# A change to a kernel

A Trainium2 kernel in raw Bass. Each change is traced through the code before it is run; then its result is given, and at the end why.

## The inputs

From the reference program:

~~~python
D_MODEL = 1024
BATCH = 1
SEQ = 512
DEPTH = 1
HEAD_DIM = 64
MIX_WIDTH = D_MODEL
A_HEADS = (MIX_WIDTH // 2) // HEAD_DIM
A_KV_HEADS = 2
A_GROUP = A_HEADS // A_KV_HEADS
B_HEADS = (MIX_WIDTH // 2) // HEAD_DIM
WINDOW = 128
BLOCK = 128
D_FF = 4 * D_MODEL
EPS = 1e-6
A_Q_W = A_HEADS * HEAD_DIM
A_KV_W = A_KV_HEADS * HEAD_DIM
B_W = B_HEADS * HEAD_DIM
IN_SPLITS = tuple(np.cumsum([A_Q_W, A_KV_W, A_KV_W, B_W, B_W, B_W]).tolist())
IN_WIDTH = A_Q_W + 2 * A_KV_W + 3 * B_W + B_HEADS
GRID_W = 64
CTX_LEN = 256
MIX_WIDTH_2 = D_MODEL
POOL_WIDTH = MIX_WIDTH_2 // 2
N_POOL_GROUPS = 4
POOL_GROUP_DIM = POOL_WIDTH // N_POOL_GROUPS
POOL_WINDOWS = (2, 4, 8, 16)
ATTN_WIDTH = MIX_WIDTH_2 - POOL_WIDTH
N_HEADS = 8
HEAD_DIM_2 = ATTN_WIDTH // N_HEADS
NA_KH = 8
NA_KW = 16
NA_QB = 16
NA_KB = 32
NA_NCB = GRID_W // NA_QB
D_FF_2 = 4 * D_MODEL
N_MOD = 6
_drawn_inputs = setup_inputs
def setup_inputs(seed=0):
    out = dict(first_inputs(seed))
    for name, value in second_inputs(seed + 1).items():
        if name != "x":
            out[name + "_2"] = value
    return out
def setup_inputs(seed=0):
    import zlib
    import numpy as np
    out = dict(_drawn_inputs(seed))
    spreads = {}
    factors = {'attn_norm_g': 4.817,
     'q_norm_a': 8.0,
     'k_norm_a': 8.0,
     'q_norm_b': 8.0,
     'k_norm_b': 8.0,
     'mlp_norm_g': 3.333,
     'ctx_2': 3.126,
     'b_mod_2': 3.074,
     'g_pre_mix_2': 16.209,
     'g_post_mix_2': 26.472,
     'g_post_mlp_2': 25.096,
     'pool_scale_2': 23.256,
     'rpb_2': 200.0,
     'sink_logits': 60.426,
     'c_ctx_2': 3.772,
     'g_pre_mlp_2': 7.008}
    for name, (base, spread) in spreads.items():
        noise = np.random.default_rng([zlib.crc32(name.encode()), seed]).standard_normal(out[name].shape)
        drawn = base * np.exp(spread * noise) if base else spread * noise
        out[name] = __import__('jax').numpy.asarray(drawn.astype(out[name].dtype))
    for name, factor in factors.items():
        out[name] = (out[name] * factor).astype(out[name].dtype)
    return out
~~~

## The kernel

This version passes the check below. Parts that the changes do not touch are left out, as marked.

~~~python
from contextlib import ExitStack
import numpy as np
import concourse.bass as bass
import concourse.mybir as mybir
F32 = mybir.dt.float32
F32R = mybir.dt.float32r
BF16 = mybir.dt.bfloat16
ALU = mybir.AluOpType
ACT = mybir.ActivationFunctionType
AXX = mybir.AxisListType.X
P = 128
D = 1024
S = 512
CTX = 256
DFF = 4096
HD = 64
NH = 8
KT = D // P
TT = S // P
CT = CTX // P
NC = 512
UK = 2
UQ = KT // UK
NCH = DFF // D
# ... lines 25 to 29 left out
KH, KW = 8, 16
# ... lines 31 to 36 left out
TABLE_MID, TABLE_LEFT, TABLE_RIGHT, TABLES = 0, 1, 9, 17
# ... lines 38 to 43 left out
PHASE = 8
# ... lines 45 to 48 left out
SLAB_MLP2 = SLAB_OUT2 + N_OUT
# ... lines 50 to 55 left out
TILE_MLP2 = TILE_OUT2 + 2 * TT
OUT2_ORDER = ((0, 0), (1, 0), (0, 1), (1, 1), (0, 2), (0, 3), (1, 2), (1, 3))
# ... lines 58 to 73 left out
def freed(g):
    for t0, before in ((TILE_MLP2, 8 * NCH), (TILE_MLP1, 0)):
        if t0 <= g < t0 + 16 * NCH:
            return t0 - before + 8 * ((g - t0) // 16) + max((g - t0) % 16 - 7, 0)
    return g + 1 - (8 * NCH if g >= TILE_MLP1 else 0)
STAT_N1, STAT_N2, STAT_CTX, STAT_N3, STAT_TAIL, STAT_FIN = 0, 4, 8, 10, 14, 22
NT_1, NT_2, NT_CTX, NT_3, NT_4 = 0, 4, 8, 10, 14
# ... lines 81 to 87 left out
MOD_SUM = {t + 4: k for k, t in enumerate(MOD_END)}
# ... lines 89 to 141 left out
class Tally:
    def __init__(self):
        self.n = {}
    def up(self, sem, k=1):
        self.n[sem.name] = self.n.get(sem.name, 0) + k
        return self.n[sem.name]
def build(nc, t, out):
    ctx = ExitStack()
    with ctx:
# ... lines 151 to 163 left out
        K = 1024
# ... lines 165 to 170 left out
        H = region(32)
        ht_hi = at("ht_hi", [P, KT, S], F32R, H)
        ht_lo = at("ht_lo", [P, KT, S], F32R, H + 16 * K)
# ... lines 174 to 186 left out
        A = region(16)
# ... lines 188 to 203 left out
        sub = at("sub", [P, TT, D], F32, A)
        T = region(8)
# ... lines 206 to 211 left out
        relu = [at(f"relu{i}", [P, NC], F32, T + 2 * K * i) for i in range(2)]
# ... lines 213 to 222 left out
        st = place("st", [P, 4, 32], F32)
        half_sq = place("half_sq", [P, TT], F32)
# ... lines 225 to 244 left out
        E = top[0]
# ... lines 246 to 264 left out
        fin_gate = at("fin_gate", [P, D], F32, E)
# ... lines 266 to 270 left out
        gp = [ps(f"gemm{i}") for i in range(4)]
        aux = [ps(f"aux{i}") for i in range(4)]
# ... lines 273 to 278 left out
        def sem(name):
            sems[name] = ctx.enter_context(nc.semaphore(name))
            return sems[name]
        x_loaded = [sem(f"x_loaded{m}") for m in range(TT)]
        ident_loaded = sem("ident_loaded")
        gain1_loaded, gain2_loaded = sem("gain1_loaded"), sem("gain2_loaded")
        heads_loaded, vec_loaded = sem("heads_loaded"), sem("vec_loaded")
        alibi_loaded, negsel_loaded = sem("alibi_loaded"), sem("negsel_loaded")
        mod_loaded, cmod_loaded, shift_loaded = sem("mod_loaded"), sem("cmod_loaded"), sem("shift_loaded")
        cx_loaded = [sem(f"cx_loaded{m}") for m in range(CT)]
        rpb_loaded, pool_loaded = sem("rpb_loaded"), sem("pool_loaded")
        rpb_again = [sem(f"rpb_again{j}") for j in range(NH // 2)]
        gate_loaded, tail_loaded, fin_loaded = sem("gate_loaded"), sem("tail_loaded"), sem("fin_loaded")
        v_shifted, out_stored = sem("v_shifted"), sem("out_stored")
        raw_loaded = [sem(f"raw_loaded{q}") for q in range(UQ)]
        hi_split, unit_split = sem("hi_split"), sem("unit_split")
        gemm_done, gemm_free = sem("gemm_done"), sem("gemm_free")
        ones_ready = sem("ones_ready")
        ssq_done, ms_done, ln_done, rs0_done, rs_done = (sem(n) for n in (
            "ssq_done", "ms_done", "ln_done", "rs0_done", "rs_done"))
        xr_step, xr_ready = sem("xr_step"), sem("xr_ready")
        xr_turned, xt_hi_done, xt_lo_done = sem("xr_turned"), sem("xt_hi_done"), sem("xt_lo_done")
        hsq_done, hms_done, hln_done, hrs0_done, hrs_done = (sem(n) for n in (
            "hsq_done", "hms_done", "hln_done", "hrs0_done", "hrs_done"))
        qn_turned, qk_stored = sem("qn_turned"), sem("qk_stored")
        row_ready, gain_spread, gain_copied, first_half, gain_copied_act = (sem(n) for n in (
            "row_ready", "gain_spread", "gain_copied", "first_half", "gain_copied_act"))
        v_copied, k_scaled, f_turned, f_step, f_act = (sem(n) for n in (
            "v_copied", "k_scaled", "f_turned", "f_step", "f_act"))
        c_ready, mix_scaled = sem("c_ready"), sem("mix_scaled")
        score_done, bias_added, max_done, exp_done = (sem(n) for n in (
            "score_done", "bias_added", "max_done", "exp_done"))
        rden_spread, rden_read, turn_read_act = sem("rden_spread"), sem("rden_read"), sem("turn_read_act")
        turned, turn_read, turn_hi, pv_done, rden_done, heads_out = (sem(n) for n in (
            "turned", "turn_read", "turn_hi", "pv_done", "rden_done", "heads_out"))
        mix_turned, mix_read = sem("mix_turned"), sem("mix_read")
        relu_done, hid_ready, hid_hi, hid_lo = (sem(n) for n in ("relu_done", "hid_ready", "hid_hi", "hid_lo"))
        silu_step, silu_act, wm_used, mod_summed, mod_rowed = (sem(n) for n in (
            "silu_step", "silu_act", "wm_used", "mod_summed", "mod_rowed"))
        mod_hi_done, mod_split = sem("mod_hi_done"), sem("mod_split")
        wm_loaded = [sem(f"wm_loaded{i}") for i in range(3)]
        b_loaded, mod_stored = ([sem(f"{n}{i}") for i in range(3)] for n in ("b_loaded", "mod_stored"))
# ... lines 321 to 326 stand in the diff
            off = table * RPB_LEN + RPB_LEN - 1 - (RPAD + h * RPH * RW + (KH - 1) * RW + RUN - 1) + 8 * b
            src = bass.AP(tensor=t["rpb"].tensor, offset=off,
                          ap=[[RW, GR], [1 + (RPB_LEN if table else 0), 8], [1, RUN]])
            return rpb_run[64 * b:64 * b + 64, h, :], src
        root0 = st[:, 3, STAT_N1:STAT_N1 + 1]
        def late_root(m):
            return {"scale": root0} if m == 0 else {}
        @block_fn(nc, ctx, "sync")
        def _(sp):
# ... lines 336 to 340 left out
            def unit(q, src, width, wait):
                if wait is not None:
# ... lines 343 to 346 left out
            def slab(s, w, c0, width):
                for q in range(UQ):
                    wait = 4 * (s - 1) + q + 1 if s else None
                    unit(q, rows(w, 0, q)[:, :, c0:c0 + width], width, wait)
# ... lines 351 to 354 left out
            for s, (c0, width) in enumerate(IN1_COLS):
                if s == 1:
# ... lines 357 to 375 left out
                    for q in range(UQ):
# ... lines 377 to 380 left out
                        sp.dma_start(raw[q][:, :, 0:256], src[:, :, c0:c0 + 256]).then_inc(raw_loaded[q], 16)
# ... lines 382 to 388 left out
            def mlp(s0, up, down):
                with sp.Fori(0, NCH) as i:
                    for a in range(2):
                        for q in range(UQ):
                            src = rows(up, 0, q)[:, :, bass.ds(i * D + a * NC, NC)]
                            unit(q, src, NC, i * 16 + (4 * (s0 + a - 1) + q + 1))
                    down_r = down.rearrange("(c u k p) n -> c u p k n", c=NCH, k=UK, p=P)
                    for a in range(2):
                        for q in range(UQ):
                            src = down_r[bass.ds(i, 1), q, :, :, a * NC:(a + 1) * NC]
                            src = src.rearrange("o p k n -> (o p) k n")
                            unit(q, src, NC, i * 16 + (4 * (s0 + a + 1) + q + 1))
# ... lines 401 to 412 left out
            for m in range(TT):
                for c0, c1 in FIN_PIECES[m]:
                    stored += 1
                    sp.wait_ge(fin_step, stored)
                    sp.dma_start(out[m * P:(m + 1) * P, c0:c1], x[:, m, c0:c1]).then_inc(out_stored, 16)
            sp.wait_ge(out_stored, 16 * stored)
        @block_fn(nc, ctx, "gpsimd")
        def _(pool):
# ... lines 421 to 425 left out
            pool.wait_ge(gemm_done, slab_end(SLAB_OUT2 - 1))
            last, w = SLAB_OUT2 + 1, (SLAB_OUT2 + 1) % 2
            for q in range(UQ):
                pool.wait_ge(raw_loaded[q], 16 * (last + 2))
                ks = slice(UK * q, UK * (q + 1))
                pool.tensor_copy(w_hi[w][:, ks, :], raw[q][:]).then_inc(hi_split, 1)
                pool.wait_ge(hi_split, 4 * last + q + 1)
# ... lines 433 to 444 left out
        def _(act):
            tally = Tally()
            def did(ins, s):
                ins.then_inc(s, 1)
                act.wait_ge(s, tally.up(s))
# ... lines 450 to 455 left out
            def high(s, q, width=NC, loaded=None, free=None):
                act.wait_ge(raw_loaded[q], loaded)
                if free is not None:
                    act.wait_ge(gemm_done, free)
# ... lines 460 to 465 left out
            def squares(ready, src, dst):
                if ready is not None:
                    act.wait_ge(*ready)
                did(act.activation(junk[:, 0:src.shape[-1]], src, ACT.Square, accum_out=dst), ssq_done)
# ... lines 470 to 476 left out
            def xt_high(n, cols, permute=False, dst=None, halves=range(2)):
                for half in halves:
                    act.wait_ge(xr_turned, 2 * n + half + 1)
# ... lines 480 to 504 left out
            def head_squares(g):
                heads = 2 if g < PHASE and FIRST[g][0] else NH
                act.wait_ge(gemm_done, g + 1)
# ... lines 508 to 566 left out
            def mix_high(kind, n):
# ... lines 568 to 571 left out
                act.wait_ge(gemm_done, TILE_OUT1)
# ... lines 573 to 582 left out
            def spread_rden(n):
# ... lines 584 to 587 left out
                cols = slice(8 * (b % 2), 8 * (b % 2) + 8)
# ... lines 589 to 602 left out
            for h in range(HALVES1):
# ... lines 604 to 630 left out
                if h in NORM2_TURN:
                    m, half = NORM2_TURN[h]
# ... lines 633 to 651 left out
            def mlp(s0, t0, up0, mod, last_down):
                def split(c, i):
                    s, q = s0 + c // 4 + 1, c % 4
                    act.wait_ge(raw_loaded[q], i * 64 + arrived(s))
                    act.wait_ge(gemm_done, i * 16 + slab_end(s - 2))
                    act.activation(w_hi[s % 2][:, UK * q:UK * (q + 1), :], raw[q][:, :, :],
                                   ACT.Copy).then_inc(hi_split, 1)
                def squared_relu(c, i):
                    act.wait_ge(gemm_done, i * 16 + (t0 + c + 1))
                    if c >= 2:
                        act.wait_ge(hid_ready, i * 8 + (up0 + c - 1))
                        act.wait_ge(hid_hi, i * 8 + (up0 + c - 1))
                    act.activation(relu[c % 2][:], gp[(t0 + c) % 4][:], ACT.Relu).then_inc(relu_done, 1)
                    act.wait_ge(relu_done, i * 8 + (up0 + c + 1))
                    act.activation(ht_hi[:, c, :], relu[c % 2][:], ACT.Square).then_inc(hid_hi, 1)
                    if c >= 2:
                        act.wait_ge(hid_lo, i * 8 + (up0 + c - 1))
                    act.activation(hid[c % 2][:], relu[c % 2][:], ACT.Square).then_inc(hid_ready, 1)
                def up(i, mod):
                    for c in range(4):
                        split(c, i)
                    for c in range(8):
                        if c in (4, 5):
                            split(2 * c - 4, i)
                            split(2 * c - 3, i)
                        squared_relu(c, i)
                        if mod:
                            modulation(16 * i + c)
                    act.wait_ge(hid_ready, i * 8 + (up0 + 8))
                    act.wait_ge(hid_hi, i * 8 + (up0 + 8))
                def chunk(i, mod):
                    up(i, mod)
                    for c in range(8, 16):
                        split(c, i)
                        if mod:
                            modulation(16 * i + c)
                chunk(0, mod)
                if mod:
                    for i in range(1, NCH - 1):
                        chunk(i, mod)
                else:
                    with act.Fori(1, NCH - 1) as i:
                        chunk(i, mod)
                up(NCH - 1, mod)
                last_down(lambda c: split(c, NCH - 1))
            def modulation(t_):
# ... lines 698 to 707 left out
                if t_ in MOD_SPLIT:
                    k = MOD_SPLIT[t_]
                    act.wait_ge(wm_used, GATE_CREDIT + KT * (k + 1))
# ... lines 711 to 722 left out
            def mod(j, k):
# ... lines 724 to 729 left out
            def norms_of_block_2(split):
                act.wait_ge(hid_lo, 8 * NCH)
# ... lines 732 to 766 left out
            t0, e0, v0, b0 = TURNED1, U1_UNITS, U1_UNITS, 2 * TT
            def copy_odd(p):
                act.wait_ge(turned, t0 + 2 * p + 2)
# ... lines 770 to 773 left out
            def exp_2(i):
                act.wait_ge(max_done, e0 + i + 1)
                if i >= 2:
                    act.wait_ge(turned, t0 + i - 1)
# ... lines 778 to 786 left out
            act.wait_ge(gemm_free, freed(TILE_OUT2 - 1))
            load(v_odd[0:64, :, :], v_2[64:P, 0:TT - 1, :], v_shifted)
            load(v_odd[64:P, :, :], v_2[0:64, 1:TT, :], v_shifted)
            for s in range(2, STEPS2):
# ... lines 791 to 793 left out
                for n in ends(s, 1):
# ... lines 795 to 797 left out
                    cols = slice(8 * (n % 2), 8 * (n % 2) + 8)
# ... lines 799 to 806 left out
                for n in ends(s, 2):
# ... lines 808 to 810 left out
                    did(act.activation(rden_t2[:], aux[3][:], ACT.Copy), rden_read)
# ... lines 812 to 815 left out
            load(mlp_scale[:], mod(0, 4), tail_loaded)
            load(mlp_shift[:], mod(0, 3), tail_loaded)
            load(mlp_gain2[:], spread(t["g_pre_mlp"]), tail_loaded)
            for e, (j, m) in enumerate(OUT2_ORDER):
                g = TILE_OUT2 + e
                k = STAT_TAIL + 2 * m
                if e == 5:
                    xt_high(NT_4, 0)
                if e == 6:
                    for q in range(UQ):
                        high_of(SLAB_MLP2, q)
                squares((gemm_done, g + 1), gp[g % 4][:], (st[:, 0, k:k + 1], half_sq[:, m:m + 1])[j])
                if j:
                    first_root(k)
                    if m == 2:
                        xt_high(NT_4 + 1, 1)
                    stat(k + 1, (tail_step, 2 * (m + 1)), x[:, m, :])
            xt_high(NT_4 + 2, 2)
            xt_high(NT_4 + 3, 3)
            load(fin_gate[:], mod(0, 5), fin_loaded)
            load(fin_gain[:], spread(t["g_post_mlp"]), fin_loaded)
            def last_norm(split):
                last = TILE_MLP2 + 16 * NCH - 2 * TT
                for c in range(8, 12):
                    split(c)
                    m = c - 8
# ... lines 842 to 848 stand in the diff
        def _(pe):
            def passes(bank, lhs, rhs, last_k=None, mid=None, ks=range(KT), mid_k=KT // 2):
                for k in ks:
                    if k == mid_k and mid is not None:
                        mid()
                    if k == KT - 1 and last_k is not None:
                        pe.wait_ge(*last_k)
                    (lh, ll), (rh, rl) = lhs(k), rhs(k)
                    pe.matmul(bank, lh, rh, start=(k == 0), stop=False)
                    pe.matmul(bank, lh, rl, start=False, stop=False)
                    mm = pe.matmul(bank, ll, rh, start=False, stop=(k == KT - 1))
                return mm
            def product(g, bank, lhs, rhs, n, wait_free=True, mid=None, mid_k=KT // 2):
                if wait_free:
                    pe.wait_ge(gemm_free, freed(g - 4))
                passes(bank[:, 0:n], lhs, rhs, mid=mid, mid_k=mid_k).then_inc(gemm_done, 1)
            def early_and_late(nt, col, banks, early, late, wait_bank, turns, permute=False, turn_k=KT // 2):
                pe.wait_ge(xt_lo_done, 2 * (nt + 2))
                for j in range(4):
                    wait_bank(j)
                    mid = (lambda: turn_rows(nt + turns[j], permute)) if j in turns else None
                    passes(early(banks[j]), col(j), lambda k: (early(xt_hi[:, k, :]), early(xt_lo[:, k, :])),
                           mid=mid, mid_k=turn_k)
                pe.wait_ge(xt_lo_done, 2 * (nt + TT))
                for j in range(4):
                    passes(late(banks[j]), col(j), lambda k: (late(xt_hi[:, k, :]), late(xt_lo[:, k, :]))
                           ).then_inc(gemm_done, 1)
            def tokens(hi, lo, m):
                return lambda k: (hi[:, k, m * P:(m + 1) * P], lo[:, k, m * P:(m + 1) * P])
            def all_tokens(hi, lo, n=S):
                return lambda k: (hi[:, k, 0:n], lo[:, k, 0:n])
            def w_cols(s, n=NC, c0=0):
                return lambda k: (w_hi[slot(s)][:, k, c0:c0 + n], w_lo[slot(s)][:, k, c0:c0 + n])
            def turn_half(n, half, permute=False):
# ... lines 883 to 907 left out
            def first_product():
# ... lines 909 to 937 left out
                rows_lo((6, 7)).then_inc(gemm_done, 1)
            def split_ready(s):
                pe.wait_ge(unit_split, 4 * (s + 1))
            def turn_heads(u):
                pe.wait_ge(gemm_free, u + 1)
# ... lines 943 to 948 left out
                bank = aux[u % 4 if u < PHASE else 3]
# ... lines 950 to 960 left out
            for g, (s, m) in list(enumerate(FIRST))[1:]:
# ... lines 962 to 965 left out
                product(g, gp[g % 4], tokens(xt_hi, xt_lo, m), w_cols(s, KV_W if s == 1 else NC),
                        KV_W if s == 1 else NC, wait_free=g >= 4, mid=lambda: between(g),
                        mid_k=2 if g < TT - 1 else KT // 2)
            def part_product(g, k0, k1):
                s, m = g // 4, g % 4
                if k0 == 0:
                    if g < PHASE + 2:
                        pe.wait_ge(gemm_free, g - 1)
                    elif g == PHASE + 2:
                        pe.wait_ge(qk_stored, 7)
                    else:
                        pe.wait_ge(gemm_free, g - 2)
# ... lines 978 to 981 left out
                if k1 == KT - 1:
                    mm.then_inc(gemm_done, 1)
# ... lines 984 to 989 left out
            def scores(p):
# ... lines 991 to 993 left out
                if p == 0:
                    pe.wait_ge(gemm_free, 6)
# ... lines 996 to 1003 left out
                bank = [gp[score_bank(2 * p + e)] for e in range(2)]
# ... lines 1005 to 1015 left out
                else:
                    if p == 16:
# ... lines 1018 to 1020 left out
                        pe.wait_ge(gemm_free, TILE_OUT1 - 1)
# ... lines 1022 to 1052 left out
            def values(p):
# ... lines 1054 to 1058 left out
                elif p == 16:
                    pe.wait_ge(gemm_free, TILE_OUT1)
# ... lines 1061 to 1089 left out
            def out_half(kind, n, j):
# ... lines 1091 to 1097 left out
                elif e < 15:
                    pe.wait_ge(gemm_free, TILE_OUT1 + min(e, 13))
                bank, w = gp[out_bank(e)], (SLAB_OUT1 + kind) % 2
                lhs = tokens(xt_hi, xt_lo, n)
                for k in range(4):
                    lh, ll = lhs(4 * kind + k)
                    rh, rl = w_hi[w][:, 4 * j + k, :], w_lo[w][:, 4 * j + k, :]
                    pe.matmul(bank[:], lh, rh, start=(k == 0), stop=False)
                    pe.matmul(bank[:], lh, rl, start=False, stop=False)
                    mm = pe.matmul(bank[:], ll, rh, start=False, stop=(k == 3))
                mm.then_inc(gemm_done, 1)
            for h in range(HALVES1):
# ... lines 1110 to 1127 left out
                if h in NORM2_TURN:
                    m, half = NORM2_TURN[h]
                    if half == 0:
                        pe.wait_ge(xr_ready, NT_2 + m + 1)
                        pe.wait_ge(rden_read, m + 2)
                    else:
                        pe.wait_ge(xt_lo_done, 2 * (NT_2 + m) + 1)
# ... lines 1135 to 1148 stand in the diff
                    weights(0)
                    if turns is not None:
                        early_and_late(nt, lambda j: w_cols(s0, P, j * P), [gp[(t0 + j) % 4] for j in range(4)],
                                       lambda ap: ap[:, 0:EARLY], lambda ap: ap[:, EARLY:S],
                                       lambda j: bank_free(j, i), turns, turn_k=turn_k)
                    for c in range(0 if turns is None else 4, 8):
                        weights(c)
                        bank_free(c, i)
                        passes(gp[(t0 + c) % 4][:], w_cols(s0 + c // 4, P, (c % 4) * P), all_tokens(xt_hi, xt_lo),
                               mid=(lambda: sum_mod(MOD_SUM[16 * i + c])) if mod and 16 * i + c in MOD_SUM else None
                               ).then_inc(gemm_done, 1)
                    for c in range(8, 16):
                        weights(c)
# ... lines 1162 to 1167 stand in the diff
                               (lambda: sum_mod(MOD_SUM[16 * i + c])) if mod and 16 * i + c in MOD_SUM else None
                               ).then_inc(gemm_done, 1)
                chunk(0, mod, None, turns)
                if mod:
                    for i in range(1, NCH - 1):
                        chunk(i, mod, None)
# ... lines 1174 to 1180 stand in the diff
                    pe.wait_ge(mod_rowed, k)
                pe.matmul(aux[0][0:1, :], ones_r[:], mod_hi[:], start=True, stop=False)
                pe.matmul(aux[0][0:1, :], ones_r[:], mod_lo[k % 2][:], start=False, stop=True).then_inc(mod_summed, 1)
            def turns_of_block_2(c):
                if c in (10, 11):
                    if c == 10:
                        pe.wait_ge(mod_rowed, len(MOD_BLOCKS))
# ... lines 1188 to 1190 left out
            mlp(SLAB_MLP1, TILE_MLP1, 0, NT_2, True, {1: 2, 2: 3}, turns_of_block_2)
            g = TILE_IN2
            def wait_bank(j):
                pe.wait_ge(gemm_free, freed(TILE_IN2 + j - 4))
            split_ready(SLAB_IN2)
            early_and_late(NT_3, lambda j: w_cols(SLAB_IN2, P, j * P), [gp[(g + j) % 4] for j in range(4)],
# ... lines 1197 to 1201 left out
            for j in range(4):
                product(g, gp[g % 4], w_cols(SLAB_IN2 + 1, P, j * P), all_tokens(xt_hi, xt_lo), S)
                g += 1
            split_ready(SLAB_IN2 + 2)
            for j in range(4):
                product(g, gp[g % 4], w_cols(SLAB_IN2 + 2, P, j * P), all_tokens(xt_hi, xt_lo), S)
                g += 1
            for j in range(4):
                product(g, gp[g % 4], w_cols(SLAB_IN2 + 2, P, j * P), all_tokens(ct_hi, ct_lo, CTX), CTX)
# ... lines 1211 to 1213 left out
            for j in range(4):
                mm = pe.matmul(aux[j][:], pool_w[:, j, :], pooled[:, j, :], start=True, stop=True)
# ... lines 1216 to 1223 left out
            def last_values():
# ... lines 1225 to 1228 left out
                product(TILE_OUT2 - 1, aux[3], tokens(xt_hi, xt_lo, TT - 1), w_cols(SLAB_IN2 + 3), NC, wait_free=False,
                        mid=first_turns, mid_k=5)
            t0, e0, v0, b0 = TURNED1, U1_UNITS, U1_UNITS, 2 * TT
            def out_product_2(e, ks=range(KT)):
                j, m = OUT2_ORDER[e]
                mm = passes(gp[(TILE_OUT2 + e) % 4][:], tokens(xt_hi, xt_lo, m), w_cols(SLAB_OUT2 + j), ks=ks,
                            mid={4: lambda: turn_rows(NT_4), 6: lambda: turn_rows(NT_4 + 1)}.get(e))
                if ks[-1] == KT - 1:
                    mm.then_inc(gemm_done, 1)
# ... lines 1238 to 1245 left out
            def scores_2(p):
# ... lines 1247 to 1250 left out
                else:
                    pe.wait_ge(gemm_free, freed(TILE_OUT2 - 3 + p))
# ... lines 1253 to 1260 left out
            def turn_probs_2(p, e):
# ... lines 1262 to 1264 left out
                if p:
                    pe.wait_ge(*((turn_read, t0 + p), (turn_read_act, p))[e])
# ... lines 1267 to 1278 left out
            def values_2(p):
                n, h = PAIRS2[p]
                pe.wait_ge(turn_read, t0 + p + 1)
# ... lines 1282 to 1286 left out
                for b in range(4):
                    for e in range(2):
                        cols = slice((h + e) * HD, (h + e + 1) * HD)
                        if b >= 2:
                            v = v_c[:, b - 2, cols]
                        elif KSTART[n] % P == 0:
                            v = v_2[:, KSTART[n] // P + b, cols]
                        else:
                            v = v_odd[:, KSTART[n] // P + b, cols]
                        mm = pe.matmul(aux[2][e * HD:(e + 1) * HD, (h // 2) * P:(h // 2 + 1) * P], v,
# ... lines 1297 to 1308 left out
                for n in ends(s, 2):
                    turn_rden_2(n)
                values_2(s - 2)
                if s <= len(PAIRS2):
                    turn_probs_2(s - 1, 1)
            out_rows_ahead(2)
            pe.wait_ge(mix_read, b0 + TT)
            for e in range(len(OUT2_ORDER)):
# ... lines 1317 to 1323 stand in the diff
            def did(ins, s):
                ins.then_inc(s, 1)
                dve.wait_ge(s, tally.up(s))
            did(dve.memset(ones_row[:], 1.0), row_ready)
            dve.memset(ones_col[:], 1.0)
            did(dve.memset(ones_full[:], 1.0), ones_ready)
            did(dve.tensor_copy(ones_r[:], ones_col[:]), ones_ready)
            def refine_heads(neg_ms, u, tmp):
                did(dve.tensor_tensor(tmp, neg_ms, u, ALU.mult), hrs_done)
                did(dve.tensor_tensor(tmp, tmp, u, ALU.mult), hrs_done)
                did(dve.scalar_tensor_tensor(u, tmp, 3 / LN_SCALE, u, ALU.add, ALU.mult), hrs_done)
            def mean_square(k, squares):
                dve.wait_ge(ssq_done, squares)
                did(dve.tensor_scalar(st[:, 1, k:k + 1], st[:, 0, k:k + 1], -1.0 / D, -EPS, ALU.mult, ALU.add),
                    ms_done)
            def refine(k):
                dve.wait_ge(rs0_done, k + 1)
                u = st[:, 3, k:k + 1]
                did(dve.tensor_scalar(st[:, 2, k:k + 1], st[:, 1, k:k + 1], u, u, ALU.mult, ALU.mult), rs_done)
                did(dve.scalar_tensor_tensor(u, st[:, 2, k:k + 1], 3 / LN_SCALE, u, ALU.add, ALU.mult), rs_done)
            def stat(k, squares=None):
                mean_square(k, k + 1 if squares is None else squares)
                refine(k)
            def scaled(n, k, src, gain, shift=None):
# ... lines 1348 to 1350 left out
                ins = dve.scalar_tensor_tensor(dst[:], src, st[:, 3, k:k + 1], gain, ALU.mult, ALU.mult)
                if shift is None:
                    did(ins, xr_ready)
                else:
                    did(ins, xr_step)
                    did(dve.tensor_tensor(dst[:], dst[:], shift, ALU.add), xr_ready)
            def xt_low(n, cols, permute=False, dst=None, halves=range(2)):
                hi, lo = (xt_hi, xt_lo) if dst is None else dst
                for half in halves:
                    dve.wait_ge(xt_hi_done, 2 * n + half + 1)
# ... lines 1361 to 1395 left out
            def head_rows(g):
                s, m = FIRST[g] if g < PHASE else (g // 4, g % 4)
                heads = 2 if s == 1 else NH
                bank = banks[in_bank(g)]
# ... lines 1400 to 1407 left out
                if s == 1:
# ... lines 1409 to 1412 left out
                    first = qn[g % 2][:, P + HD:2 * P]
# ... lines 1414 to 1516 left out
            def heads_1(kind, n):
                b = TT * kind + n
                dve.wait_ge(exp_done, 8 * b + 8)
                cols = slice(8 * (b % 2), 8 * (b % 2) + 8)
# ... lines 1521 to 1542 left out
            def add_half(kind, m, j):
                e = OUT1_ORDER.index((kind, m, j))
                dve.wait_ge(gemm_done, TILE_OUT1 + e + 1)
                cols = x[:, m, j * NC:(j + 1) * NC]
# ... lines 1547 to 1557 left out
            for h in range(HALVES1):
# ... lines 1559 to 1561 left out
                for g in range(16, 4 * N_IN1):
                    if tile_end(g) + 1 == h:
                        dve.wait_ge(gemm_done, g + 1)
# ... lines 1565 to 1598 left out
                if h in NORM2_TURN:
                    m, half = NORM2_TURN[h]
                    xt_low(NT_2 + m, m, halves=[half])
                for n in halves_of(SPREAD1, h):
                    heads_1(1, n)
                for unit in halves_of(LOW1, h):
                    low(*unit)
            mean_square(STAT_N2 + 3, STAT_N2 + 4)
# ... lines 1607 to 1615 stand in the diff
                                low(s0 + e // 4 + 1, e % 4, i)
                    for c in range(16):
                        bank = gp[(t0 + c) % 4]
                        lows(*{0: (0, 1, 2, 3), 4: (4, 5), 5: (6, 7), 8: (8,), 12: (12,)}.get(c, ()))
                        if c < 8:
                            dve.wait_ge(hid_hi, i * 8 + (up0 + c + 1))
                            dve.wait_ge(hid_ready, i * 8 + (up0 + c + 1))
# ... lines 1623 to 1632 stand in the diff
                                dve.tensor_tensor(cols, cols, bank[:], ALU.add).then_inc(gemm_free, 1)
                            if c % 4 < 3:
                                lows(c + 1)
                            if after is not None:
                                dve.wait_ge(gemm_free, i * 8 + (f0 + c - 7))
                                after(c)
                        if mod:
                            modulation(16 * i + c)
                chunk(0, mod, None, fresh)
                if mod:
                    for i in range(1, NCH - 1):
                        chunk(i, mod, None)
                else:
                    with dve.Fori(1, NCH - 1) as i:
# ... lines 1647 to 1653 stand in the diff
                if t_ in MOD_SPLIT:
                    split_mod(MOD_SPLIT[t_])
                for e in range(2 * mod_units(t_ - 1), 2 * mod_units(t_)):
                    modulate(e)
            def modulate(e):
                u, row = e // 2, e % 2
                k, kt = u // UQ, (u % UQ) * UK + row
                acc = mod_acc[k % 2][:]
# ... lines 1662 to 1667 left out
                if kt == 0:
                    ins = dve.tensor_scalar(acc, w, c, None, ALU.mult)
                else:
                    ins = dve.scalar_tensor_tensor(acc, w, c, acc, ALU.mult, ALU.add)
# ... lines 1672 to 1676 left out
            def mod_rows(k):
                dve.wait_ge(b_loaded[k % 3], 16 * (k // 3 + 1))
                dve.wait_ge(mod_summed, k + 1)
                dve.tensor_tensor(mod_row[k % 3][:], aux[0][0:1, :], mod_row[k % 3][:], ALU.add).then_inc(mod_rowed, 1)
            def norms_of_block_2(c):
                m = c - 8
                if m == 0:
                    dve.wait_ge(cmod_loaded, 48)
                    did(dve.scalar_tensor_tensor(cmod_scale[:], cmod_scale[:], 1.0, mod_gain[:], ALU.add, ALU.mult),
                        mod_made)
                    dve.wait_ge(mod_loaded, 16)
                    did(dve.scalar_tensor_tensor(mod_scale[:], mod_scale[:], 1.0, mod_gain[:], ALU.add, ALU.mult),
# ... lines 1689 to 1714 left out
            for j in range(4):
                win = 2 ** (j + 1)
                dve.wait_ge(gemm_done, g + 1)
# ... lines 1718 to 1725 left out
                first = 8 - win // 2
# ... lines 1727 to 1736 left out
            for j in range(4):
                dve.wait_ge(gemm_done, g + 1)
# ... lines 1739 to 1742 left out
            for j in range(4):
                dve.wait_ge(gemm_done, g + 1)
                did(dve.tensor_copy(keys_2[:, j, 0:S], gp[g % 4][:]), gemm_free)
                g += 1
            for j in range(4):
                dve.wait_ge(gemm_done, g + 1)
# ... lines 1749 to 1755 left out
            for m in range(CT):
                dve.wait_ge(gemm_done, g + 1)
                did(dve.tensor_copy(v_c[:, m, :], gp[g % 4][:]), gemm_free)
                g += 1
            for m in range(TT - 1):
                dve.wait_ge(gemm_done, g + 1)
# ... lines 1762 to 1764 left out
            t0, e0, v0, b0 = TURNED1, U1_UNITS, U1_UNITS, 2 * TT
            def maximum_2(i):
                n, h = PAIRS2[i // 2]
                bank = gp[(i + 2) % 4]
# ... lines 1769 to 1779 left out
            def copy_even(p):
                dve.wait_ge(turned, t0 + 2 * p + 1)
# ... lines 1782 to 1789 left out
            dve.wait_ge(gemm_done, g + 1)
            did(dve.tensor_copy(v_2[:, TT - 1, :], aux[3][:]), gemm_free)
            for s in range(2, STEPS2):
                for n in ends(s, 1):
# ... lines 1794 to 1796 left out
                    cols = slice(8 * (n % 2), 8 * (n % 2) + 8)
# ... lines 1798 to 1815 left out
            did(dve.tensor_tensor(mix_gate[:], mix_gate[:], mix_gain[:], ALU.mult), mod_made)
            for e, (j, m) in enumerate(OUT2_ORDER):
                g = TILE_OUT2 + e
                k = STAT_TAIL + 2 * m
                cols = slice(j * NC, (j + 1) * NC)
                if e == 5:
                    xt_low(NT_4, 0)
                if e == 6:
                    dve.wait_ge(unit_split, 4 * SLAB_MLP2)
                    for q in range(UQ):
                        low(SLAB_MLP2, q)
                dve.wait_ge(gemm_done, g + 1)
                dve.wait_ge(ssq_done, tail_squares(e))
                if j:
                    did(dve.tensor_tensor(st[:, 0, k:k + 1], st[:, 0, k:k + 1], half_sq[:, m:m + 1], ALU.add),
                        tail_step)
                    mean_square(k, tail_squares(e))
                did(dve.tensor_tensor(sub[:, m, cols], gp[g % 4][:], mix_gate[:, cols], ALU.mult), gemm_free)
                if j:
                    refine(k)
                    did(dve.scalar_tensor_tensor(x[:, m, :], sub[:, m, :], st[:, 3, k:k + 1], x[:, m, :],
                                                 ALU.mult, ALU.add), tail_step)
                    if m == 0:
                        dve.wait_ge(tail_loaded, 16 * 3)
                        did(dve.scalar_tensor_tensor(mlp_scale[:], mlp_scale[:], 1.0, mlp_gain2[:], ALU.add, ALU.mult),
                            mod_made)
                    if m == 2:
                        xt_low(NT_4 + 1, 1)
                    if m == 3:
                        scaled(NT_4 + 2, k - 1, x[:, 2, :], mlp_scale[:], mlp_shift[:])
                    stat(k + 1, tail_squares(e) + 1)
                    if m != 2:
# ... lines 1848 to 1855 stand in the diff
                if 9 <= c <= 12:
                    m = c - 9
                    dve.wait_ge(ssq_done, first + m)
                    did(dve.tensor_tensor(sub[:, m, 0:NC], sub[:, m, 0:NC], fin_gate[:, 0:NC], ALU.mult), tail_step)
                    did(dve.tensor_scalar(half_sq[:, m:m + 1], half_sq[:, m:m + 1], -1.0 / D, -EPS, ALU.mult, ALU.add),
                        tail_step)
                m = c - 12
# ... lines 1863 to 1870 stand in the diff
                for c0, c1 in FIN_PIECES[m]:
# ... lines 1872 to 1878 stand in the diff
def tail_squares(e):
    return STAT_TAIL + e + 1 + sum(j for j, m in OUT2_ORDER[:e])
def score_cols(n, kind):
    return ((0 if n else P), 257) if kind == 0 else (0, (n + 1) * P)
def score_blocks(n, kind):
    return ([0, 1] if n else [1]) if kind == 0 else list(range(n + 1))
def token_cols(dst, half, m, permute):
    if not permute:
        return dst[:, 4 * half:4 * half + 4, m * P:(m + 1) * P]
    return dst[:, 4 * half:4 * half + 4, :].rearrange("p k (b s) -> p k b s", s=64)[:, :, :, 16 * m:16 * m + 16]
def bank_cols(bank, permute):
    if not permute:
        return bank[:].rearrange("p (k s) -> p k s", k=4)
    return bank[:].rearrange("p (k b s) -> p k b s", k=4, s=16)
def grid_cols(dst, n):
    return dst[:, 4:8, :].rearrange("p k (r s) -> p k r s", s=GW)[:, :, :, 16 * n:16 * n + 16]
def grid_bank(bank):
    return bank[:].rearrange("p (k r s) -> p k r s", k=4, s=16)
# ... lines 1897 to 1928 left out
def kernel(**inputs):
# ... lines 1930 to 1937 left out
    for k in range(TABLES):
        first = -KW // 2 if k < TABLE_LEFT else TABLE_LEFT - k if k < TABLE_RIGHT else TABLE_RIGHT - k - KW // 2
# ... lines 1940 to 1964 left out
~~~

## The check

Each version is built for the chip and then run in the instruction-level simulator with its race detector on. The run must end, and the outputs must be finite and agree with the reference within bounds. A version can fail by a data race, a semaphore race, a deadlock, NaN or inf, wrong values, a read of memory that it has not written, or a refusal by the build. The simulator fills memory that was never written with NaN and refuses most reads of bytes that still belong to an earlier tile.

## Change 1, to the kernel above

~~~diff
--- before.py
+++ after.py
@@ -321,6 +321,7 @@
         pool_step, pool_done, pool_mixed, pool_hi = (sem(n) for n in (
             "pool_step", "pool_done", "pool_mixed", "pool_hi"))
         pool_scaled, pool_lo = sem("pool_scaled"), sem("pool_lo")
+        last_half, half_added = sem("last_half"), sem("half_added")
         mod_made, tail_step, fin_step = sem("mod_made"), sem("tail_step"), sem("fin_step")
         GATE_CREDIT = 1
         def rpb_part(h, b, table):
@@ -842,7 +843,10 @@
                     squares((gemm_free, freed(last + m)), sub[:, m, 0:NC], half_sq[:, m:m + 1])
                 for m in range(TT):
                     k = STAT_FIN + m
-                    squares((gemm_free, freed(last + TT + m)), sub[:, m, NC:D], st[:, 0, k:k + 1])
+                    mid = NC if m < TT - 1 else NC + NC // 2
+                    if m == TT - 1:
+                        squares((half_added, 1), sub[:, m, NC:mid], st[:, 0, k + 1:k + 2])
+                    squares((gemm_free, freed(last + TT + m)), sub[:, m, mid:D], st[:, 0, k:k + 1])
                     first_root(k)
             mlp(SLAB_MLP2, TILE_MLP2, 8 * NCH, False, last_norm)
         @block_fn(nc, ctx, "tensor")
@@ -1135,14 +1139,14 @@
                     turn_half(NT_2 + m, half)
                 for kind, n, j in halves_of(OUT1_HALF, h):
                     out_half(kind, n, j)
-            def mlp(s0, t0, up0, nt, mod, turns, mid, turn_k=KT // 2):
+            def mlp(s0, t0, up0, nt, mod, turns, mid, turn_k=KT // 2, halves=False):
                 f0 = freed(t0 - 1)
                 def bank_free(c, i):
                     if 4 <= c < 12:
                         pe.wait_ge(relu_done, i * 8 + (up0 + c - 3))
                     else:
                         pe.wait_ge(gemm_free, i * 8 + (f0 + (c - 3 if c < 4 else c - 11)))
-                def chunk(i, mod, mid, turns=None):
+                def chunk(i, mod, mid, turns=None, halves=False):
                     def weights(c):
                         if c % 4 == 0:
                             pe.wait_ge(unit_split, i * 16 + 4 * (s0 + c // 4 + 1))
@@ -1162,6 +1166,11 @@
                         bank_free(c, i)
                         if c == 8:
                             pe.wait_ge(hid_lo, i * 8 + (up0 + 7))
+                        if halves and c == 15:
+                            for c0, done in ((0, last_half), (NC // 2, gemm_done)):
+                                passes(gp[(t0 + c) % 4][:, c0:c0 + NC // 2], tokens(ht_hi, ht_lo, c % 4),
+                                       w_cols(s0 + c // 4, NC // 2, c0)).then_inc(done, 1)
+                            continue
                         passes(gp[(t0 + c) % 4][:], tokens(ht_hi, ht_lo, c % 4), w_cols(s0 + c // 4),
                                (hid_lo, i * 8 + (up0 + 8)) if c == 8 else None,
                                (lambda: mid(c)) if mid is not None else
@@ -1174,7 +1183,7 @@
                 else:
                     with pe.Fori(1, NCH - 1) as i:
                         chunk(i, mod, None)
-                chunk(NCH - 1, mod, mid)
+                chunk(NCH - 1, mod, mid, halves=halves)
             def sum_mod(k):
                 pe.wait_ge(mod_split, k + 1)
                 if k:
@@ -1317,7 +1326,7 @@
                 if e >= 4:
                     pe.wait_ge(gemm_free, freed(TILE_OUT2 + e - 4))
                 out_product_2(e, range(KT // 2 if e < 3 else 0, KT))
-            mlp(SLAB_MLP2, TILE_MLP2, 8 * NCH, NT_4, False, {2: 2, 3: 3}, None, turn_k=2)
+            mlp(SLAB_MLP2, TILE_MLP2, 8 * NCH, NT_4, False, {2: 2, 3: 3}, None, turn_k=2, halves=True)
         @block_fn(nc, ctx, "vector")
         def _(dve):
             tally = Tally()
@@ -1607,9 +1616,9 @@
             norm2_rows(3)
             xt_low(NT_2 + 2, 2)
             xt_low(NT_2 + 3, 3)
-            def mlp(s0, t0, acc, up0, mod, after, fresh=False):
+            def mlp(s0, t0, acc, up0, mod, after, fresh=False, split=None):
                 f0 = freed(t0 - 1)
-                def chunk(i, mod, after, fresh=False):
+                def chunk(i, mod, after, fresh=False, split=None):
                     def lows(*cs):
                         for e in cs:
                             if not isinstance(i, int) or 4 * i + s0 + e // 4 + 1 < SLABS:
@@ -1623,10 +1632,14 @@
                             dve.tensor_tensor(ht_lo[:, c, :], hid[c % 2][:], ht_hi[:, c, :].bitcast(F32),
                                               ALU.subtract).then_inc(hid_lo, 1)
                         else:
+                            if split is not None and c == 15:
+                                split(bank)
                             dve.wait_ge(gemm_done, i * 16 + (t0 + c + 1))
                             if c == 8:
                                 dve.wait_ge(hid_lo, i * 8 + (up0 + 8))
                             cols = acc[:, c % 4, (c // 4 - 2) * NC:(c // 4 - 1) * NC]
+                            if split is not None and c == 15:
+                                cols, bank = cols[:, NC // 2:NC], bank[:, NC // 2:NC]
                             if fresh:
                                 dve.tensor_copy(cols, bank[:]).then_inc(gemm_free, 1)
                             else:
@@ -1647,7 +1660,7 @@
                         chunk(i, mod, None)
                 dve.wait_ge(gemm_free, f0 + 8 * (NCH - 1))
                 tally.up(gemm_free, 8 * NCH)
-                chunk(NCH - 1, mod, after)
+                chunk(NCH - 1, mod, after, split=split)
             def modulation(t_):
                 if t_ in MOD_SUM:
                     mod_rows(MOD_SUM[t_])
@@ -1848,8 +1861,18 @@
                         scaled(NT_4 + m, k + 1, x[:, m, :], mlp_scale[:], mlp_shift[:])
             xt_low(NT_4 + 2, 2)
             xt_low(NT_4 + 3, 3)
+            FIRST_FIN = tail_squares(len(OUT2_ORDER) - 1) + 2
+            def first_half_of_last(bank):
+                m, cols = TT - 1, slice(NC, NC + NC // 2)
+                dve.wait_ge(last_half, 1)
+                did(dve.tensor_tensor(sub[:, m, cols], sub[:, m, cols], bank[:, 0:NC // 2], ALU.add), half_added)
+                did(dve.tensor_tensor(relu[m % 2][:, 0:NC // 2], sub[:, m, cols], fin_gate[:, cols], ALU.mult), tail_step)
+                dve.wait_ge(ssq_done, FIRST_FIN + TT + m)
+                k = STAT_FIN + m
+                did(dve.scalar_tensor_tensor(half_sq[:, m:m + 1], st[:, 0, k + 1:k + 2], -1.0 / D, half_sq[:, m:m + 1],
+                                             ALU.mult, ALU.add), tail_step)
             def last_norm(c):
-                first = tail_squares(len(OUT2_ORDER) - 1) + 2
+                first = FIRST_FIN
                 if c == 9:
                     dve.wait_ge(fin_loaded, 32)
                     did(dve.tensor_tensor(fin_gate[:], fin_gate[:], fin_gain[:], ALU.mult), mod_made)
@@ -1863,8 +1886,9 @@
                 if m < 0:
                     return
                 k = STAT_FIN + m
-                did(dve.tensor_tensor(relu[m % 2][:], sub[:, m, NC:D], fin_gate[:, NC:D], ALU.mult), tail_step)
-                dve.wait_ge(ssq_done, first + TT + m)
+                mid = NC if m < TT - 1 else NC + NC // 2
+                did(dve.tensor_tensor(relu[m % 2][:, mid - NC:NC], sub[:, m, mid:D], fin_gate[:, mid:D], ALU.mult), tail_step)
+                dve.wait_ge(ssq_done, first + TT + m + (m == TT - 1))
                 did(dve.scalar_tensor_tensor(st[:, 1, k:k + 1], st[:, 0, k:k + 1], -1.0 / D, half_sq[:, m:m + 1],
                                              ALU.mult, ALU.add), ms_done)
                 refine(k)
@@ -1872,7 +1896,7 @@
                     gated = sub[:, m, c0:c1] if c1 <= NC else relu[m % 2][:, c0 - NC:c1 - NC]
                     did(dve.scalar_tensor_tensor(x[:, m, c0:c1], gated, st[:, 3, k:k + 1], x[:, m, c0:c1],
                                                  ALU.mult, ALU.add), fin_step)
-            mlp(SLAB_MLP2, TILE_MLP2, sub, 8 * NCH, False, last_norm, fresh=True)
+            mlp(SLAB_MLP2, TILE_MLP2, sub, 8 * NCH, False, last_norm, fresh=True, split=first_half_of_last)
 FIN_PIECES = [((0, NC), (NC, D))] * (TT - 1) + [((0, NC), (NC, NC + NC // 2), (NC + NC // 2, D))]
 SINK_STEPS = 2 + 5 + 4
 POOL_STEPS = 1 + (1 + 2 + 3 + 4) + 2 * 4
~~~

### Trace

1. Hunks in order.
 - Semaphores: `last_half`, `half_added` are created.
 - ACT `last_norm`: for m=3 the square over `sub[:, 3, 512:1024]` becomes two, 512:768 into `st[:, 0, k+1]` and 768:1024 into `st[:, 0, k]`.
 - PE `mlp`/`chunk`: new flag `halves`; at c=15 of the last chunk, two 256-column groups go into bank `gp[(t0+15)%4]`, the first incrementing `last_half`, the second `gemm_done`.
 - PE call: `halves=True` for the MLP2 call only.
 - DVE `mlp`/`chunk`: `split(bank)` is called before the c=15 wait; afterwards `cols, bank` shrink to columns 256:512.
 - DVE `first_half_of_last`: adds bank columns 0:256 to `sub`, writes `relu[1][:, 0:256]`, folds a partial sum into `half_sq[:, 3]`.
 - DVE `last_norm`: `mid`, and one more `ssq_done` count for m=3.

2. Semaphore counts. `squares` runs `did(..., ssq_done)`, one increment each. `FIRST_FIN` is the count after the first of the four left-half squares, so those are FIRST_FIN+0 to +3. The right halves are +4, +5, +6 for m=0,1,2; for m=3 the new square is +7 and the last is +8. The split waits `FIRST_FIN + TT + m` = FIRST_FIN+7, and `last_norm` at c=15 waits `first + TT + m + (m == TT - 1)` = first+8. Both match.

3. Do `gemm_done` and `gemm_free` still agree? PE increments `gemm_done` once at c=15, after the second half, and `continue` skips the old increment. DVE still increments `gemm_free` once at c=15, on the `tensor_tensor` over the narrowed columns. `last_half` and `half_added` each have one producer and reach 1. Tile totals are unchanged.

4. Could ACT and DVE wait on each other? ACT's m=2 `first_root` precedes the new square and needs DVE's `ms_done` for m=2. That comes from `after(14)`, which DVE runs before it enters c=15. At c=15 DVE waits `last_half` (PE), increments `half_added`, then waits FIRST_FIN+7. ACT waits `half_added` 1, squares, and increments. DVE then waits `gemm_done`, adds, and increments `gemm_free`; ACT's last square waits `freed(last + 7)`. PE needs nothing from DVE between the halves. There is no cycle.

5. New columns and buffers. `k + 1` = 22+3+1 = 26, inside the 32 columns of `st`. ACT writes `st[:, 0, 26]` before DVE reads it, ordered by `ssq_done`. `half_sq[:, 3]` was turned into -s/D - EPS at c=12 (m = c-9 = 3), so the fused step adds -s'/D properly. `relu[1]` was last used at m=1, whose reads ended under `did` waits on `fin_step`. The split writes columns 0:256 and `last_norm` writes 256:512, so `FIN_PIECES` for m=3 reads only written columns. The algebra is complete: 0:512, 512:768 and 768:1024 all enter the mean.

6. Operands. `w_cols(s0 + 3, 256, c0)` slices k rows and columns 0:256 or 256:512. DVE takes one PSUM input, `bank[:, 0:256]`, beside one SBUF input, which the Trainium skill's PSUM page allows. `cols[:, 256:512]` equals `sub[:, 3, 768:1024]`. In the last chunk `fresh` is False, so the add branch runs. All are legal.

7. Does the second group's `start=(k == 0)` damage the first half's sums? On the Trainium skill's PSUM page, a first matmul clears the written-bits of the whole bank over the quadrants it writes, but not the data. The first group has issued its last accumulation, and PE matmuls complete in program order, so columns 0:256 keep their finished values and nothing accumulates there again. This closes as to values.

8. Who holds the bank when DVE reads it? PE program order at c=15:
 `for c0, done in ((0, last_half), (NC // 2, gemm_done)):` then `passes(gp[(t0 + c) % 4][:, c0:c0 + NC // 2], ...)`.
 The first pass is 8 k-tiles × 3 = 24 matmuls of 256 columns; the last increments `last_half`. PE waits for nothing before the second 24 matmuls: no `wait_ge` lies between the two passes, and `passes` gets neither `last_k` nor `mid`. They write columns 256:512 of the same `gp` tensor on all 128 partitions.
 DVE does `dve.wait_ge(last_half, 1)` and then `tensor_tensor(sub[:, m, cols], sub[:, m, cols], bank[:, 0:NC // 2], ALU.add)`. This reads columns 0:256 of that tensor on all 128 partitions.

9. Are these one bank or two? A product of `NC` = 512 fp32 columns is 2048 bytes per partition, exactly one 2 KiB bank, and one matmul output must fit in one bank. `gp[(t0+15)%4]` receives 512-column products at every other c, so halves 0:1024 and 1024:2048 bytes share one bank and the same four quadrants. The bytes are disjoint, but the Trainium skill's PSUM page guards by bank × quadrant: a PE write beside a VectorE read at disjoint columns of one bank still collides, and colliding reads return wrong data.

10. Could the timing keep them apart? At the page's warm rate, 24 matmuls of 256 columns take 24 × about 109 ns, about 2.6 µs. The DVE add of 256 fp32 elements starts as soon as `last_half` fires, unless DVE is still in `last_norm(14)`. That work is a chain of small operations plus the `rs0_done` round trip through ACT, begun after tile 14, while PE spends another 2.6 µs on the first half of tile 15. DVE may be late, but no semaphore makes it wait for the second half before its first read. DVE's `gemm_done` wait for tile 15 comes after `split(bank)`. So nothing orders the second half's writes against the read.

11. Does the surrounding code keep engines apart by bank? In the OUT2 loop DVE executes `dve.wait_ge(ssq_done, tail_squares(e))` even for j=0, where it uses no square. Its visible effect there is to hold DVE's read of `gp[g % 4]` until ACT's read of that bank ends. The other `gp` uses printed here also wait for `gemm_done` of the whole tile. In `early_and_late` a bank is written in two parts, but `gemm_done` is raised only after the late part, so no reader gets in between. The new code is the one printed place where a reader enters an unfinished bank.

12. Other accesses: ACT's new square reads `sub[:, 3, 512:768]` after `half_added`, while DVE writes `relu[1]` and later `sub[:, 3, 768:1024]`. These bytes are disjoint and ordered. Those accesses are clean.

13. Weighing: counts, arithmetic, initialization and liveness close. What remains is DVE's read of `bank[:, 0:NC // 2]` against PE's unguarded writes to the other half of the same bank, on the same partitions. No line orders them, and the timing makes an overlap likely. The forecast is a PSUM bank conflict, met at c=15 of the last MLP2 chunk. The residual doubt is whether the detector judges by bank rather than by bytes.

Verdict before the run: it fails with a data race (chance of passing: 10 in 100).

### Result

The version failed with a data race.

~~~text
PsumBankConflict: PSUM bank conflict (core 0): DVE READ(gemm1) and the earlier PE WRITE(gemm1) both use PSUM bank 1, partitions 0-31, and nothing orders them: the earlier instruction is PE instruction #5818 and engine DVE is only synchronized with PE instructions through #5794.
Prior Instruction I-9271 :  PE Matmult out=[dt.float32@gemm1_set+256:[[512, 128], [1, 256]]] in=[dt.float32r@w_hi0_53_set+3840:[[4096, 128], [1, 256]], dt.float32r@ht_lo_61_set+3968:[[4096, 128], [1, 128]]] start_tensor_calc=False stop_tensor_calc=True tile_size=(128, 128) tile_position=(0, 0)  update:S[gemm_done]++1
Current Instruction I-12178 : DVE TensorTensor wait:S[last_half]>=1 out=[dt.float32@sub_95_set+3584:[[4096, 128], [1, 256]]] in=[dt.float32@sub_95_set+3584:[[4096, 128], [1, 256]], dt.float32@gemm1_set:[[512, 128], [1, 256]]] op=AluOpType.add  update:S[half_added]++1
~~~

## Trying a fix

Steps 8 and 9 found this fault. The write in I-9271 is `gemm1_set+256`, PE #5818; I-12178 reads `gemm1_set` after `last_half`, which covers PE only through #5794. The 24 later matmuls are the second half's, so each half needs its own bank.

~~~diff
--- before.py
+++ after.py
@@ -1168,6 +1168,7 @@
                             pe.wait_ge(hid_lo, i * 8 + (up0 + 7))
                         if halves and c == 15:
-                            for c0, done in ((0, last_half), (NC // 2, gemm_done)):
-                                passes(gp[(t0 + c) % 4][:, c0:c0 + NC // 2], tokens(ht_hi, ht_lo, c % 4),
+                            for b, c0, done in ((c, 0, last_half), (c + 1, NC // 2, gemm_done)):
+                                bank_free(b, i)
+                                passes(gp[(t0 + b) % 4][:, c0:c0 + NC // 2], tokens(ht_hi, ht_lo, c % 4),
                                        w_cols(s0 + c // 4, NC // 2, c0)).then_inc(done, 1)
                             continue
@@ -1640,5 +1641,5 @@
                             cols = acc[:, c % 4, (c // 4 - 2) * NC:(c // 4 - 1) * NC]
                             if split is not None and c == 15:
-                                cols, bank = cols[:, NC // 2:NC], bank[:, NC // 2:NC]
+                                cols, bank = cols[:, NC // 2:NC], gp[(t0 + c + 1) % 4][:, NC // 2:NC]
                             if fresh:
                                 dve.tensor_copy(cols, bank[:]).then_inc(gemm_free, 1)
~~~

The second half moves to the bank of c = 12. `bank_free(16, i)` waits for `f0 + 5` plus `i * 8`, which counts DVE's read of tile 12, and that read needs nothing from tile 15, so no cycle forms. DVE reads the new bank after `gemm_done`. No tile follows, and the increment counts stay the same. The remaining risk is a second fault in the left-out lines, such as another use of column 26 of `st`. Chance of passing: 90 in 100.

The patched version passed the check.

The run confirms that the patch cures the fault: the halves use different banks, so DVE's early read beside PE's second half is kept. "each half needs its own bank" says too much, since waiting for `gemm_done` would also order the read, without that overlap. The second half now waits for DVE's read of tile 12; the `bank_free` call for b = c repeats the wait already made. The patched version was not run on a chip.

## Why change 1 failed

The deciding rule is on the Trainium skill's PSUM page: guard by bank × quadrant, not by address. Before the change, DVE read this tile only after `gemm_done` for all of it.

By the same page a chip is exposed too: overlapping accesses raise `PSUM_COLLISION` and can return wrong read data. Chip behaviour of this kernel: not run.

The trace in hindsight. Steps 8 and 9 decided it, and both hold but for one detail: step 9 has `gp[(t0+15)%4]` receive products "at every other c", while of a chunk's products it receives those of c = 3, 7, 11 and 15. The size of one bank stands. Step 11 goes beyond the print: `maximum_2` takes `gp[(i + 2) % 4]` with its wait left out, so it is not shown that the other printed `gp` uses all wait for `gemm_done` of the whole tile, nor that the new code is "the one printed place" where a reader enters an unfinished bank. Step 13's open doubt, whether the detector judges "by bank rather than by bytes", is settled: it reported disjoint columns of one bank. Step 4 leans on `first_root`, whose body is left out, and step 10's 2.6 µs is a timing estimate; the verdict needs neither. The trace named no second fault, and the patched version showed none.

To carry over. When one PSUM tile's product is split so that a reader may start after the first part, check whether the remaining matmuls still write the same bank and quadrants; disjoint columns do not separate them; a different bank, different quadrants of the bank or a wait for the last part does.
